# A change to a kernel

A Trainium2 kernel in raw Bass. Each change is traced through the code before it is run; then its result is given, and at the end why.

## The inputs

From the reference program:

~~~python
D_MODEL = 1024
BATCH = 1
SEQ = 256
DEPTH = 2
N_HEADS = 16
HEAD_DIM = D_MODEL // N_HEADS
N_MIXERS = 2
GRID_W = 64
NA_ROWS = 8
NA_COLS = 16
DIL_GROUPS = ((128, 1), (512, 4), (2048, 16))
N_GROUPS = len(DIL_GROUPS)
BAND_BLOCK = 128
D_FF = -(-8 * D_MODEL // (3 * 256)) * 256
RMS_EPS = 1e-6
NEG_INF = -1e30
N_A_LAYERS = (DEPTH + 1) // 2
N_B_LAYERS = DEPTH // 2
MEM_LEN = 256
EPS = 1e-6
N_NORMS = 8
D_FF_2 = 2816
RW_HEADS = 8
RW_HEAD_DIM = 64
RW_WIDTH = RW_HEADS * RW_HEAD_DIM
RW_DECAY_RANK = 64
RW_AAA_RANK = 64
RW_GATE_RANK = 128
RW_LN_EPS = 64e-5
RW_SIZES = (RW_WIDTH, RW_WIDTH, RW_WIDTH, RW_DECAY_RANK, RW_AAA_RANK, RW_GATE_RANK)
RW_IN = 3 * RW_WIDTH + RW_DECAY_RANK + RW_AAA_RANK + RW_GATE_RANK
RT_HEADS = 4
RT_KEY_DIM = 128
RT_VAL_DIM = 128
RT_WIDTH = RT_HEADS * RT_VAL_DIM
RT_CHUNK = 128
RT_ROPE_BASE = 10000.0
RT_SIZES = (RT_HEADS * RT_KEY_DIM, RT_HEADS * RT_KEY_DIM, RT_WIDTH, RT_WIDTH)
RT_IN = 2 * RT_HEADS * RT_KEY_DIM + 2 * RT_WIDTH
def setup_inputs(seed=0):
    out = dict(first_inputs(seed))
    for name, value in second_inputs(seed + 1).items():
        if name != "x":
            out[name + "_2"] = value
    return out
def setup_inputs(seed=0):
    import zlib
    import numpy as np
    out = dict(_drawn_inputs(seed))
    spreads = {}
    factors = {'mem_norm_g_2': 3.376,
     'rw_w2_2': 3.726,
     'rw_a0_2': 3.626,
     'rw_k_k_2': 2.827,
     'rw_ln_g_2': 6.831,
     'rw_ln_b_2': 6.542,
     'rt_gn_g_2': 6.495,
     'rt_gn_b_2': 6.355,
     'dsa_q_norm_g_2': 6.546,
     'dsa_kv_norm_g_2': 8.0,
     'sc_conv_b_2': 55.553}
    for name, (base, spread) in spreads.items():
        noise = np.random.default_rng([zlib.crc32(name.encode()), seed]).standard_normal(out[name].shape)
        drawn = base * np.exp(spread * noise) if base else spread * noise
        out[name] = __import__('jax').numpy.asarray(drawn.astype(out[name].dtype))
    for name, factor in factors.items():
        out[name] = (out[name] * factor).astype(out[name].dtype)
    return out
~~~

## The kernel

This version passes the check below. Parts that the changes do not touch are left out, as marked.

~~~python
from contextlib import ExitStack
import numpy as np
import concourse.bass as bass
from concourse import mybir
P = 128
D = 1024
T = 256
KT = D // P
FF = 2816
FT = FF // P
CHUNK = 2048
HEADS, HD = 16, 64
EPS = 1e-6
# ... lines 14 to 19 left out
STAGES = (
# ... lines 21 to 29 left out
NV = 0
# ... lines 31 to 49 left out
def small_parts(w):
    two = lambda a: a.reshape(2, P, 512).transpose(1, 0, 2).reshape(P, 1024)
    return {"wa2": np.concatenate([w["rw_w2_2"][0], w["rw_a2_2"][0]], axis=0), "g2": w["rw_g2_2"][0],
            "uq": two(w["dsa_w_uq_2"][0].reshape(256, 512)), "qi": two(w["dsa_w_qi_2"][0].reshape(256, 512)),
            "uk": w["dsa_w_uk_2"][0].reshape(4, P, P).transpose(1, 0, 2).reshape(P, 512),
            "uv": w["dsa_w_uv_2"][0].transpose(1, 0, 2).reshape(P, 512)}
def proj_chunks(kind):
    return {"na": 12, "ffn": FT, "dil": 36, "rwrt": 15, "xa": 6, "dsa": 9}[kind]
def out_tiles(kind):
# ... lines 59 to 65 stand in the diff
            return ctx.enter_context(nc.sbuf_tensor(name, shape, dt))
        sems = {}
# ... lines 68 to 71 left out
        NORM = {"sq": KT, "hi": KT, "lo": KT, "st": 1, "mv": 1, "rs": 1, "bc": 1, "rb": 1}
# ... lines 73 to 76 left out
        def shares(tag, group, adds):
            for n, by in adds.items():
                base[tag, n] = (f"{group}_{n}", count.get((group, n), 0))
                count[group, n] = base[tag, n][1] + by
        for s_, (kind_, _) in enumerate(stages):
# ... lines 82 to 88 stand in the diff
            return sem(base[tag, n][0] if (tag, n) in base else f"{tag}_{n}")
        def at(tag, n, value):
            return sg(tag, n), value + (base[tag, n][1] if (tag, n) in base else 0)
        xT = sb("xT", [P, KT, T])
        xh = sb("xh", [P, KT, T], F32R)
# ... lines 94 to 96 left out
        wlo = sb("wlo", [P, 3, CHUNK], F32R)
        vecs = sb("vecs", [P, NV])
        cst = sb("cst", [P, 3 * 128 + 16])
        rB = sb("rB", [P, T])
        rP = sb("rP", [P, T])
# ... lines 102 to 107 stand in the diff
        ar_at = -(-nc.sbuf_base // 64) * 64
        AR = nc.alloc_sbuf_tensor_at("AR", [P, 2 * FT, T], F32R, offset=ar_at)
        FS = (nc.sbuf_usable_end - ar_at - 16 * T * 4) // 4 // 16 * 16
        F0 = nc.alloc_sbuf_tensor_at("F0", [P, FS], F32, offset=ar_at + 16 * T * 4)
# ... lines 112 to 115 left out
        acc = [ctx.enter_context(nc.psum_tensor(f"acc{i}", [P, 512], F32)) for i in range(4)]
        pj = [ctx.enter_context(nc.psum_tensor(f"pj{i}", [P, 512], F32)) for i in range(3)]
        mb = ctx.enter_context(nc.psum_tensor("mb", [P, 512], F32))
        def v(name, k):
            return vecs[:, VCOL[name] + k:VCOL[name] + k + 1]
# ... lines 121 to 123 left out
        def arena():
            at = [0]
            def take(*shape):
                n = int(np.prod(shape))
                a = F0[:, at[0]:at[0] + n]
                at[0] += n
                assert at[0] <= FS, (at[0], FS)
                if len(shape) == 2:
                    a = a.rearrange("p (a b) -> p a b", b=shape[1])
                elif len(shape) == 3:
                    a = a.rearrange("p (a b c) -> p a b c", b=shape[1], c=shape[2])
                elif len(shape) == 4:
                    a = a.rearrange("p (a b c d) -> p a b c d", b=shape[1], c=shape[2], d=shape[3])
                return a
# ... lines 138 to 142 left out
        pj_free = sem("pj_free")
# ... lines 144 to 149 left out
        def chunk_loop(eng, w, n, body, peel=0, is_proj=False, last=False):
            g0, p0 = w.g, w.p
            for c in range(peel):
                body(c, g0 + c, (g0 + c) % 3, (g0 + c) // 3, p0 + c, (p0 + c) % 3)
            rest = n - peel
            q = max(0, (rest - 3) // 3) if last else rest // 3
            c0 = peel
            if q > 1:
                with eng.Fori(0, q) as i:
                    for j in range(3):
                        s = c0 + j
                        body(i * 3 + s, i * 3 + (g0 + s), (g0 + s) % 3, i + (g0 + s) // 3,
                             i * 3 + (p0 + s), (p0 + s) % 3)
                c0 += 3 * q
            for c in range(c0, n):
                body(c, g0 + c, (g0 + c) % 3, (g0 + c) // 3, p0 + c, (p0 + c) % 3)
            w.g += n
            if is_proj:
                w.p += n
        def mm3(o, slot, b, k_hi, k_lo, first, last, inc=None):
# ... lines 170 to 179 left out
        mid_tile = []
        split_tag = []
        def tile_fm(bank, half, slot, hs=xh, ls=xl, off=0, lofs=0):
# ... lines 183 to 185 left out
                    nc.tensor.wait_ge(*at(first_of, "lo", k + 1))
# ... lines 187 to 191 left out
        def pair_tm(bank, slot, hs=xh, ls=xl, off=0, lofs=0):
# ... lines 193 to 220 left out
        def act_hi(act, g, gs, it, c):
            if isinstance(g, int) and g + 3 >= NCH:
                return
            act.wait_ge(w_used, g + 1)
            act.wait_ge(w_raw[gs], (it + 2) * 16)
            nc.scalar.activation(whi[:, gs, :], raw[:, gs, :], ACT.Copy).then_inc(w_hi, 1)
        def dve_lo(dve, g, gs):
            if isinstance(g, int) and g + 3 >= NCH:
                return
# ... lines 230 to 237 stand in the diff
        SQ = F0[:, SQoff:SQoff + KT * T].rearrange("p (k t) -> p k t", t=T)
        def perm_view(a):
# ... lines 240 to 242 left out
        def stat_pe(pe, tag, k, src):
            pe.wait_ge(*at(tag, "sq", k + 1))
# ... lines 245 to 247 left out
            if k == KT - 1:
                x.then_inc(sg(tag, "st"), 1)
        def stats_pe(pe, tag, src=None):
            for k in range(KT):
                stat_pe(pe, tag, k, SQ if src is None else src)
        def stats_dve(dve, tag, half=1.0):
            dve.wait_ge(*at(tag, "st", 1))
            nc.vector.tensor_scalar(nt[:, 0:2], mb[:, 510:512], 1.0 / (D * half * half), EPS / (half * half),
                                    ALU.mult, ALU.add).then_inc(sg(tag, "mv"), 1)
        def stats_pool(gp, tag, rs):
            gp.wait_ge(*at(tag, "mv", 1))
            nc.gpsimd.tensor_tensor(rs, nt[:, 0:2], power[:, 0:2], ALU.pow).then_inc(sg(tag, "rs"), 1)
        def bcast_pe(pe, tag, rs):
            pe.wait_ge(*at(tag, "rs", 1))
            for t in range(2):
                last = nc.tensor.matmul(mb[:, t * P:(t + 1) * P], rs[:, t:t + 1].to_broadcast([P, P]), ident,
                                        start=True, stop=True)
            last.then_inc(sg(tag, "bc"), 1)
        def bcast_dve(dve, tag, dst):
            dve.wait_ge(*at(tag, "bc", 1))
            nc.vector.tensor_copy(dst, mb[:, 0:T]).then_inc(sg(tag, "rb"), 1)
            dve.wait_ge(*at(tag, "rb", 1))
        def pre_act(act, tag, gain, perm):
            for k in range(KT):
                if tag != "s0pre":
                    act.wait_ge(*at(tag, "x", k + 1))
                src = xT[:, k, :]
                nc.scalar.activation(SQ[:, k, :] if not perm else perm_view(SQ[:, k, :]),
                                     src if not perm else natural(src), ACT.Square).then_inc(sg(tag, "sq"), 1)
                nc.scalar.activation(xh[:, k, :] if not perm else perm_view(xh[:, k, :]),
                                     src if not perm else natural(src), ACT.Copy,
                                     scale=v(gain, k)).then_inc(sg(tag, "hi"), 1)
        def pre_lo(dve, tag, gain, perm, k):
# ... lines 281 to 283 left out
            nc.vector.scalar_tensor_tensor(f(xl[:, k, :]), n(xT[:, k, :]), v(gain, k), f(xh[:, k, :].bitcast(F32)),
                                           ALU.mult, ALU.subtract).then_inc(sg(tag, "lo"), 1)
# ... lines 286 to 299 left out
        def post_act(act, w, tag):
            for b in range(4):
# ... lines 302 to 305 left out
                nc.scalar.activation(SQ[:, 2 * b:2 * b + 2, :].rearrange("p k t -> p (k t)"), acc[b][:, :],
                                     ACT.Square).then_inc(sg(tag, "sq"), 2)
            act_phase(act, w, 1)
        def post_dve(dve, w, tag, gain, half, nxt):
            stats_dve(dve, tag, half)
            bcast_dve(dve, tag, rB[:, :])
            for k in range(KT):
# ... lines 313 to 315 left out
                nc.vector.tensor_tensor(xT[:, k, :], xT[:, k, :], tmp, ALU.add).then_inc(sg(nxt[0], "x"), 1)
                if nxt[1] and k > 0:
                    pre_lo(dve, nxt[0], nxt[1], nxt[2], k - 1)
            if nxt[1]:
# ... lines 320 to 326 stand in the diff
                pe.wait_ge(w_lo, g + 1)
                pe.wait_ge(*at(tag, ready, nk))
                for n in range(8):
                    for kk in range(2):
                        x = mm3(acc[n // 2][:, (n % 2) * T:(n % 2 + 1) * T], gs, kk * 8 + n, AR[:, k0 + kk, :],
                                AR[:, lo_at + k0 + kk, :], False, kk == 1)
                    if n == 7:
# ... lines 334 to 339 stand in the diff
                stat_pe(pe, post, 6, SQ)
                stat_pe(pe, post, 7, SQ)
                bcast_pe(pe, post, rsc[:, 0:2])
            def body(c, g, gs, it, p, ps):
                if isinstance(c, int) and c == nk // 2 - 1:
                    last_chunk(g)
                    return
                pe.wait_ge(w_lo, g + 1)
                for kk in range(2):
                    pe.wait_ge(*at(tag, ready, c * 2 + kk + 1))
                    for n in range(8):
                        if isinstance(c, int):
                            kt = 2 * c + kk
                            ah, al = AR[:, kt, :], AR[:, lo_at + kt, :]
                            first = kt == 0 and n % 2 == 0
                        else:
                            ah = AR[:, bass.ds(c * 2 + kk, 1), :]
                            al = AR[:, bass.ds(c * 2 + (kk + lo_at), 1), :]
# ... lines 358 to 367 stand in the diff
                pe.wait_ge(pj_free, p + 1)
                j = c % 3 if isinstance(c, int) else None
                tiles(c, (gs - w.g) % 3, pj[ps], gs).then_inc(w_used, 1)
                if after_chunk:
                    after_chunk.pop(0)()
            chunk_loop(pe, w, n, body, peel=min(n, len(after_chunk)), is_proj=True)
        def pair_pe(pe, w):
            tag = split_tag.pop()
            for c in range(2):
                pe.wait_ge(w_lo, w.g + c + 1)
                pe.wait_ge(pj_free, w.p + c + 1)
            for k in range(KT):
                pe.wait_ge(*at(tag, "lo", k + 1))
# ... lines 381 to 390 left out
        def attn_pe(pe, tag, units, u0, deep=2, after=lambda i: None):
            def scores(u, U):
                if u >= 2:
                    pe.wait_ge(*at(tag, "sm", u - 1))
                if "ready" in U:
                    pe.wait_ge(pj_free, 3 + U["ready"])
# ... lines 397 to 399 left out
                last.then_inc(sg(tag, "s"), 1)
# ... lines 401 to 426 left out
        def attn_dve(dve, tag, units, u0, finish, after=lambda i: None, busy=()):
# ... lines 428 to 454 left out
        def attn_act(act, tag, units, u0, finish, after=lambda i: None):
            def exps(u, U):
                act.wait_ge(*at(tag, "sm", u + 1))
                S = Sb[:, u % 2, 0:U["nk"]]
                nc.scalar.activation(S, S, ACT.Exp, bias=sm[:, u % 2:u % 2 + 1],
                                     accum_out=sm[:, 2 + u % 2:3 + u % 2]).then_inc(sg(tag, "p"), 1)
# ... lines 461 to 482 left out
        def split_out(tag, perm, o_bank=o_bank):
            def dst(a):
                return a if not perm else a.rearrange("p (l r) -> p r l", r=4)
            def src(a):
                return a if not perm else a.rearrange("p (r l) -> p r l", r=4)
            def hi(grp):
                nc.scalar.activation(dst(AR[:, grp, :]), src(o_bank(grp)), ACT.Copy).then_inc(sg(tag, "oh"), 1)
            def lo(dve):
# ... lines 491 to 497 left out
        def ffn(tag):
# ... lines 499 to 502 left out
            M = F0[:, sh + 1024:sh + 1280]
            def pe_f(pe, w):
# ... lines 505 to 511 left out
            def dve_f(dve, w):
                def body(c, g, gs, it, p, ps):
                    dve.wait_ge(w_used, g + 1)
                    nc.vector.tensor_tensor(GU.rearrange("p (a t) -> p a t", a=2),
                                            pj[ps][:, :].rearrange("p (a t) -> p a t", a=2),
                                            rP[:, None, :].to_broadcast([P, 2, T]), ALU.mult).then_inc(pj_free, 1)
                    if not isinstance(c, int) or c:
                        dve_lo(dve, g, gs)
                    dve.wait_ge(*at(tag, "th", c + 1))
                    nc.vector.scalar_tensor_tensor(A, TH, 1.0, GU[:, 0:T], ALU.add, ALU.mult)\
                        .then_inc(sg(tag, "a"), 1)
                    dve.wait_ge(*at(tag, "a", c + 1))
                    nc.vector.scalar_tensor_tensor(M, A, 0.5, GU[:, T:2 * T], ALU.mult, ALU.mult)\
                        .then_inc(sg(tag, "m"), 1)
                    dve.wait_ge(*at(tag, "hi2", c + 1))
                    nc.vector.tensor_tensor(AR[:, bass.ds(c + FT, 1), :] if not isinstance(c, int) else AR[:, c + FT, :],
                                            M, (AR[:, bass.ds(c, 1), :] if not isinstance(c, int)
                                                else AR[:, c, :]).bitcast(F32),
                                            ALU.subtract).then_inc(sg(tag, "lo2"), 1)
                chunk_loop(dve, w, FT, body, peel=2, is_proj=True)
                out_dve(dve, w, FT)
            def act_f(act, w):
                def body(c, g, gs, it, p, ps):
                    if not isinstance(c, int) or c != 1:
                        act_hi(act, g, gs, it, c)
                    if isinstance(c, int) and c == 0:
                        act_hi(act, g + 1, (g + 1) % 3, (g + 1) // 3, c)
                    act.wait_ge(pj_free, p + 4)
                    nc.scalar.activation(TH, GU[:, 0:T], ACT.Tanh, scale=0.5).then_inc(sg(tag, "th"), 1)
                    act.wait_ge(*at(tag, "m", c + 1))
                    nc.scalar.activation(AR[:, bass.ds(c, 1), :] if not isinstance(c, int) else AR[:, c, :],
                                         M, ACT.Copy).then_inc(sg(tag, "hi2"), 1)
# ... lines 544 to 549 stand in the diff
            ntr = 2 if na else 6
            QBs, KBs, VBs = ([take(ntr, T) for _ in range(2)], [take(ntr, T) for _ in range(2)],
                             [take(ntr, 2, P) for _ in range(2)])
# ... lines 553 to 568 left out
            def units_of(ps_):
                QB, KB, VB = QBs[ps_ % 2], KBs[ps_ % 2], VBs[ps_ % 2]
                out_ = []
                for hl in range(2):
                    for hp_ in range(2):
                        for t in range(2):
# ... lines 575 to 578 left out
                            if na:
                                sc = [(QB[rows, hl, tt], KB[rows, hl, :], 0, T)]
                                pv = [(VB[:, hl, j, rows], j * P) for j in range(2)]
                                nk = T
# ... lines 583 to 585 left out
                            else:
# ... lines 587 to 592 left out
                                nk = 512
# ... lines 594 to 599 left out
            def pe_f(pe, w):
# ... lines 601 to 613 left out
            def dve_f(dve, w):
                def evac(ps_, c):
# ... lines 616 to 619 left out
                    def fm(half, d, scale):
                        return nc.vector.scalar_tensor_tensor(d, bank[:, half * T:(half + 1) * T], scale, rP[:, :],
                                                              ALU.mult, ALU.mult)
# ... lines 623 to 641 left out
                nc.vector.tensor_copy(nt[:, 8:9], rsc[:, 2:3]).then_inc(sg(tag, "tab"), 1)
# ... lines 643 to 651 left out
            def act_f(act, w):
# ... lines 653 to 656 left out
            def load(sp):
                if na:
                    for i in range(4):
                        rows = slice(64 * (i % 2), 64 * (i % 2) + 64)
                        for r in range(4):
                            src = bass.AP(tensor=rpb.tensor, offset=(7 - i + r) * 31 + 15,
                                          ap=[[HEADS * 465, 64], [465, HEADS], [1, 64]])
                            sp.dma_start(NB[rows, i // 2, :, r * 64:(r + 1) * 64], src).then_inc(sg(tag, "tl"), 16)
                    sp.dma_start(MK, c_dram("na_mask")).then_inc(sg(tag, "tl"), 16)
                else:
                    sp.dma_start(DM.rearrange("p a n -> p (a n)"), c_dram("dist")).then_inc(sg(tag, "tl"), 16)
            return pe_f, dve_f, act_f, load
        def xattn(tag, kind):
# ... lines 670 to 683 stand in the diff
                          soft=lambda S, ps: nc.vector.tensor_scalar(S, ps, P ** -0.5, None, ALU.mult),
                          out=o_bank(h)[:, t * P:(t + 1) * P], grp=h, end=t == 1)
                     for h in range(XH) for t in range(2)]
            def pe_f(pe, w):
                def k_tiles(c, j, bank, slot):
                    tile_fm(bank, 0, slot, AR, AR, 16, 24)
                    return tile_fm(bank, 1, slot, AR, AR, 16, 24)
# ... lines 691 to 700 stand in the diff
                pe.wait_ge(pj_free, 3 + w.p)
                attn_pe(pe, tag, units, 0)
                out_pe(pe, w, 4, 8, tag, "od")
            def dve_f(dve, w):
                def fm(dst, scaled):
                    def body(c, g, gs, it, p, ps):
                        dve.wait_ge(w_used, g + 1)
                        src = pj[ps][:, :].rearrange("p (a t) -> p a t", a=2)
                        d = dst[:, 2 * c:2 * c + 2, :]
# ... lines 710 to 754 stand in the diff
            CQ = take(3, T)
            C2 = take(3, T)
            CK = take(T)
            WI = take(2, 8)
# ... lines 759 to 768 left out
            SC = take(2, T)
            MBs = take(2, T)
            CA = take(2, T)
            M8 = take(2, 8)
# ... lines 773 to 779 stand in the diff
            for h in range(DH):
                for t in range(2):
                    units.append(dict(
# ... lines 783 to 789 left out
            def pe_f(pe, w):
# ... lines 791 to 801 left out
                pe.wait_ge(S("sq"), 3)
# ... lines 803 to 810 left out
                pe.wait_ge(S("rs"), 1)
# ... lines 812 to 848 left out
                for h in range(DH):
                    rows = slice(64 * (h % 2), 64 * (h % 2) + 64)
                    last = nc.tensor.matmul(acc[h // 4][rows, (h // 2 % 2) * T:(h // 2 % 2 + 1) * T],
# ... lines 852 to 858 stand in the diff
                    bank = pj[w.p % 3]
                    for half in range(2):
                        i = 2 * c + half
                        src = bank[:, half * T:(half + 1) * T]
# ... lines 863 to 868 left out
                    x.then_inc(pj_free, 1)
# ... lines 870 to 875 left out
                nc.vector.tensor_scalar(nt[:, 2:4], mb[:, 510:512], 1.0 / 128, EPS, ALU.mult, ALU.add)\
                    .then_inc(S("mv"), 1)
                dve.wait_ge(S("bc"), 1)
# ... lines 879 to 906 left out
                dve.wait_ge(S("ld"), 32)
# ... lines 908 to 914 left out
                nc.vector.scalar_tensor_tensor(MBs, MBs, -1e30, CA, ALU.add, ALU.add).then_inc(S("mask"), 1)
                dve.wait_ge(S("mask"), 1)
                attn_dve(dve, tag, units, 0, lambda grp: None)
                for k in range(8):
                    kt = (k + 4) % 8
                    dve.wait_ge(S("oh"), k + 1 if k < 4 else 8)
# ... lines 921 to 927 stand in the diff
                    if c == 1:
                        act.wait_ge(pj_free, 3 + w.p)
                        for k in range(3):
                            nc.scalar.activation(C2[:, k, :], CQ[:, k, :], ACT.Square).then_inc(S("sq"), 1)
                act.wait_ge(S("q"), 3)
                for d, bank in ((QT[:, 0:2], acc[1]), (QT[:, 2:4], acc[2]), (QI[:, 0:2], acc[3]), (QI[:, 2:4], pj[0])):
                    nc.scalar.activation(d.rearrange("p a t -> p (a t)"), bank[:, :], ACT.Copy).then_inc(S("qc"), 1)
                nc.scalar.activation(CT.rearrange("p a t -> p (a t)"), mb[:, 0:T], ACT.Copy).then_inc(S("qc"), 1)
                act.wait_ge(S("ql"), 1)
                for b in range(4):
                    nc.scalar.activation(QL[:, 2 * b:2 * b + 2, :].rearrange("p a t -> p (a t)"), acc[b][:, :],
                                         ACT.Copy).then_inc(S("qlc"), 1)
# ... lines 940 to 946 left out
                def fin(grp):
                    nc.scalar.activation(OL[:, grp, :], o_bank(grp), ACT.Copy).then_inc(sg(tag, "od"), 1)
                attn_act(act, tag, units, 0, fin)
                act.wait_ge(S("cv"), 4)
                for k in range(4):
                    nc.scalar.activation(AR[:, 4 + k, :], hb[:, k, :], ACT.Copy).then_inc(S("oh"), 1)
                act.wait_ge(S("o"), 1)
# ... lines 954 to 960 stand in the diff
                act.dma_start(CA.rearrange("p a t -> p (a t)"), c_dram("causal")).then_inc(S("ld"), 16)
            return pe_f, dve_f, act_f, load
        def group_norm(dve, Y, n, sq, st, eps):
# ... lines 964 to 967 left out
            link(dve, nc.vector.tensor_tensor(sq, Y, Y, ALU.mult))
            link(dve, nc.vector.tensor_reduce(st[:, m:2 * m], sq, AXX, ALU.add))
            link(dve, nc.vector.tensor_scalar(st[:, m:2 * m], st[:, m:2 * m], 1.0 / n, eps, ALU.mult, ALU.add))
            rsqrt(dve, st[:, 0:m], st[:, m:2 * m], m, st[:, 2 * m:3 * m], st[:, 3 * m:4 * m])
# ... lines 972 to 978 stand in the diff
                if len(shape) == 2:
                    a = a.rearrange("p (a b) -> p a b", b=shape[1])
# ... lines 981 to 989 left out
            V = f(4096, 4, T)
# ... lines 991 to 1008 left out
            ST = Sb[:, :, :].rearrange("p a (b h n) -> p (a b) h n", b=2, n=C)
# ... lines 1010 to 1022 left out
            HW0, HA0 = nt[:, 8:12], nt[:, 12:16]
            SWP = f(10560, P)
            rt_stat = f(10700, 64)
            M2 = f(5120, T)
# ... lines 1027 to 1032 stand in the diff
                return slice(64 * (h % 2), 64 * (h % 2) + 64)
            def u4(bank):
                return bank[:, :].rearrange("p (a n) -> p a n", n=P)
            def pe_f(pe, w):
# ... lines 1037 to 1045 left out
                pe.wait_ge(pj_free, 3 + w.p)
                pe.wait_ge(Sx("ld"), 16 * 7)
# ... lines 1048 to 1051 left out
                rb = [pj[0], pj[1], pj[2], mb]
                for h in range(4):
# ... lines 1054 to 1057 left out
                    last.then_inc(Sx("rs"), 1)
# ... lines 1059 to 1193 left out
                for i in range(4):
                    for t in range(2):
                        last = nc.tensor.transpose(acc[2 + i // 2][:, (i % 2) * T + t * P:(i % 2) * T + (t + 1) * P],
# ... lines 1197 to 1203 stand in the diff
                dve.wait_ge(Sx("pad"), 1)
                rw_dst = [R[:, i] for i in range(4)] + [K_[:, i] for i in range(4)] + [V[:, i] for i in range(4)] \
                    + [XWG[:, 0], XWG[:, 1]]
                for c in range(15):
                    dve.wait_ge(w_used, w.g + 1)
                    bank = pj[w.p % 3]
                    for half in range(2):
                        src = bank[:, half * T:(half + 1) * T]
# ... lines 1212 to 1228 left out
                    x.then_inc(pj_free, 1)
# ... lines 1230 to 1233 left out
                dve.wait_ge(pj_free, 3 + w.p)
                dve.wait_ge(Sx("ld"), 16 * 7)
# ... lines 1236 to 1243 left out
                rb = [pj[0], pj[1], pj[2], mb]
# ... lines 1245 to 1361 left out
                for c in range(4):
# ... lines 1363 to 1374 left out
                    if c < 3:
                        dve.wait_ge(Sx("sp"), c + 1)
                        src = acc[3][:, 0:4 * C].rearrange("p (a n) -> p a n", n=C)
                        if c:
                            link(dve, nc.vector.tensor_tensor(ST[:, c, :, :], src, ST[:, c - 1, :, :], ALU.add))
                            src = ST[:, c, :, :]
# ... lines 1381 to 1397 left out
                for i in range(4):
                    Y = YF[:, i, :]
                    link(dve, nc.vector.tensor_scalar(Y, acc[2 + i // 2][:, (i % 2) * T:(i % 2 + 1) * T], v("ln_g", i),
                                                      v("ln_b", i), ALU.mult, ALU.add))
                    link(dve, nc.vector.tensor_tensor(Y, Y, V[:, i, :], ALU.add))
                    nc.vector.tensor_tensor(Y, Y, G[:, i, :], ALU.mult).then_inc(Sx("yf"), 1)
                for i in range(4):
# ... lines 1405 to 1411 stand in the diff
                act.wait_ge(pj_free, 3 + w.p)
                fl = lambda a: a.rearrange("p a t -> p (a t)")
                nc.scalar.activation(fl(TG), fl(RG), ACT.Tanh, scale=0.5).then_inc(Sx("tg"), 1)
                nc.scalar.activation(XWG[:, 1, :], XWG[:, 1, :], ACT.Tanh, scale=0.5).then_inc(Sx("sxg"), 1)
# ... lines 1416 to 1423 left out
                nc.scalar.activation(KS, KK, ACT.Square).then_inc(Sx("kks"), 1)
                act.wait_ge(Sx("h0"), 1)
                act.wait_ge(Sx("lr"), 1)
                for dst, banks, off in ((LD, (pj[0], pj[1]), HW0), (A, (acc[0], acc[1]), HA0)):
                    for i in range(4):
                        x = nc.scalar.activation(dst[:, i, :], banks[i // 2][:, (i % 2) * T:(i % 2 + 1) * T], ACT.Tanh,
                                                 scale=0.5, bias=off[:, i:i + 1])
# ... lines 1431 to 1434 left out
                for t in range(2):
                    act.wait_ge(Sx("vt"), t + 1)
                    nc.scalar.activation(TM[:, 2, t, :], acc[t][:, :], ACT.Copy).then_inc(Sx("vtc"), 1)
                act.wait_ge(Sx("L"), 1)
                nc.scalar.activation(fl(E1), fl(L), ACT.Exp).then_inc(Sx("e"), 1)
                nc.scalar.activation(fl(E2), fl(L), ACT.Exp, scale=-1.0).then_inc(Sx("e"), 1)
# ... lines 1441 to 1447 left out
                for lv in range(6):
                    for g in range(4):
                        act.wait_ge(Sx("Qp"), 4 * lv + g + 1)
                        nc.scalar.activation(AM[:, 4 * g:4 * g + 4, 3, :], u4(zb[g]), ACT.Copy).then_inc(Sx("Q"), 1)
# ... lines 1452 to 1458 stand in the diff
                    act.dma_start(dst, src).then_inc(Sx("ld"), 16)
                act.dma_start(WA2, small[:, SCOL["wa2"][0]:SCOL["wa2"][0] + 512]).then_inc(Sx("ld"), 16)
                act.dma_start(G2, small[:, SCOL["g2"][0]:SCOL["g2"][0] + 512]).then_inc(Sx("ld"), 16)
            return pe_f, dve_f, act_f, load
        from_stage = {"ffn": lambda tag, k: ffn(tag), "na": mixer, "dil": mixer, "xa": xattn, "dsa": dsa, "rwrt": rwrt}
        plan = []
        for s, (kind, idx) in enumerate(stages):
# ... lines 1466 to 1471 left out
        def _(sp):
            for k in range(KT):
                sp.dma_start(xT[:, k, :], xin[:, k, :]).then_inc(loaded, 16)
            sp.dma_start(vecs[:, :], vecs_d).then_inc(loaded, 16)
            sp.dma_start(cst[:, 0:384], consts_d[:, 0:384]).then_inc(loaded, 16)
            sp.dma_start(cst[:, 384:400], c_dram("slopes")).then_inc(loaded, 16)
            for j in range(3):
                sp.dma_start(raw[:, j, :], wstream[j, :, :]).then_inc(w_raw[j], 16)
# ... lines 1480 to 1484 left out
            for g in range(NCH // 3 * 3, NCH):
                sp.wait_ge(w_lo, g - 2)
                sp.dma_start(raw[:, g % 3, :], wstream[g, :, :]).then_inc(w_raw[g % 3], 16)
# ... lines 1488 to 1511 left out
        def _(dve):
            w = Walk()
            nc.vector.memset(nt[:, :], 0.0).then_inc(pj_free, 3)
            dve.wait_ge(pj_free, 3)
            dve.wait_ge(loaded, 16 * (KT + 3))
            pre_dve(dve, "s0pre", f"{plan[0][1]}{plan[0][2]}_pre", plan[0][1] == "dil")
            for j in range(3):
                dve.wait_ge(w_hi, j + 1)
                nc.vector.tensor_tensor(wlo[:, j, :], raw[:, j, :], whi[:, j, :].bitcast(F32),
                                        ALU.subtract).then_inc(w_lo, 1)
# ... lines 1522 to 1533 left out
        @block.gpsimd
        def _(gp):
            nc.gpsimd.memset(power[:, :], -0.5).then_inc(sem("power"), 1)
# ... lines 1537 to 1548 stand in the diff
        @block.tensor
        def _(pe):
            w = Walk()
# ... lines 1552 to 1557 left out
def extra_tiles(kind, idx, w):
    if kind == "xa":
        fm = [fm_tile(w[n][idx], h * P) for n in ("xa_wq_2", "xa_wk_2") for h in range(4)]
# ... lines 1561 to 1605 left out
def host_arrays(stages, w):
    chunks = []
    for kind, idx in stages:
# ... lines 1609 to 1613 left out
    stream = np.stack(chunks)
    cols = lambda a: np.ascontiguousarray(np.asarray(a).reshape(-1, P).T)
    gains = {}
    for kind, idx in STAGES:
        if kind == "ffn" and idx < 2:
            a = (w["norm_ffn_pre"][idx], w["norm_ffn_post"][idx])
        elif kind in ("na", "dil"):
# ... lines 1621 to 1627 left out
    gains.update(mem_g=w["mem_norm_g_2"], mu=w["rw_mu_2"][0], w0=w["rw_w0_2"][0], a0=w["rw_a0_2"][0],
                 k_k=w["rw_k_k_2"][0], k_a=w["rw_k_a_2"][0], r_k=w["rw_r_k_2"][0], ln_g=w["rw_ln_g_2"][0],
                 ln_b=w["rw_ln_b_2"][0], gn_g=w["rt_gn_g_2"][0], gn_b=w["rt_gn_b_2"][0],
                 qn=w["dsa_q_norm_g_2"][0], kvn=w["dsa_kv_norm_g_2"][0], cw0=w["sc_conv_w_2"][0, 0],
                 cw1=w["sc_conv_w_2"][0, 1], cw2=w["sc_conv_w_2"][0, 2], cb=w["sc_conv_b_2"][0])
# ... lines 1633 to 1639 stand in the diff
    return np.stack([p_[63 - q:63 - q + len(a)] for q in range(64)])
def const_tables():
# ... lines 1642 to 1682 left out
        at, n = SCOL[name]
        s[:, at:at + n] = a
    return s
def kernel(**inputs):
# ... lines 1687 to 1689 left out
    arrays = host_arrays(STAGES, w)
    nc = bacc.Bacc("TRN2", target_bir_lowering=False, num_devices=1)
# ... lines 1692 to 1698 stand in the diff
    return np.ascontiguousarray(y.transpose(1, 0, 2).reshape(D, T).T)[None]
~~~

## The check

Each version is built for the chip and then run in the instruction-level simulator with its race detector on. The run must end, and the outputs must be finite and agree with the reference within bounds. A version can fail by a data race, a semaphore race, a deadlock, NaN or inf, wrong values, a read of memory that it has not written, or a refusal by the build. The simulator fills memory that was never written with NaN and refuses most reads of bytes that still belong to an earlier tile.

## Change 1, to the kernel above

~~~diff
--- before.py
+++ after.py
@@ -59,7 +59,7 @@
     return {"na": 8, "ffn": FT, "dil": 8, "rwrt": 8, "xa": 4, "dsa": 8}[kind]
 def n_chunks(stages):
     return sum(proj_chunks(k) + out_tiles(k) // 2 for k, _ in stages)
-def build_program(nc, stages, wstream, xin, memin, vecs_d, consts_d, rpb, small, out):
+def build_program(nc, stages, wstream, xin, memin, memtok, vecs_d, consts_d, rpb, small, out):
     NCH = n_chunks(stages)
     with ExitStack() as ctx:
         def sb(name, shape, dt=F32):
@@ -82,7 +82,7 @@
             shares(f"s{s_}pre", "pre", {**NORM, "x": KT if s_ else 0})
             shares(f"s{s_}", "ffn" if kind_ == "ffn" else "attn", ADDS[kind_])
             if kind_ == "xa":
-                shares(f"s{s_}m", "mem", {**NORM, "n": KT, "ld": 16})
+                shares(f"s{s_}m", "mem", {"ld": 32, "sq": 2, "mv": 1, "rs": 1, "bc": 1, "rb": 1, "hi": KT, "lo": KT})
             shares(f"s{s_}post", "post", {"sq": KT, "st": 1, "mv": 1, "rs": 1, "bc": 1, "rb": 1, "ob": 3})
         shares("end", "pre", {"x": KT})
         def sg(tag, n):
@@ -102,6 +102,8 @@
         rsc = sb("rsc", [P, 4])
         nt = sb("nt", [P, 16])
         power = sb("power", [P, 4])
+        mn = sb("mn", [P, 8])
+        rM = sb("rM", [P, T])
         sm = sb("sm", [P, 16])
         Sb = sb("Sb", [P, 2, 512])
         PTb = sb("PTb", [P, 2, 512])
@@ -230,8 +232,11 @@
             dve.wait_ge(w_hi, g + 4)
             nc.vector.tensor_tensor(wlo[:, gs, :], raw[:, gs, :], whi[:, gs, :].bitcast(F32),
                                     ALU.subtract).then_inc(w_lo, 1)
-        def out_dve(dve, w, nk):
-            chunk_loop(dve, w, nk // 2 - 1, lambda c, g, gs, it, p, ps: dve_lo(dve, g, gs), peel=1, last=True)
+        def out_dve(dve, w, nk, beside=lambda dve, c: None):
+            def body(c, g, gs, it, p, ps):
+                dve_lo(dve, g, gs)
+                beside(dve, c)
+            chunk_loop(dve, w, nk // 2 - 1, body, peel=1, last=True)
         def act_phase(act, w, n, is_proj=False):
             chunk_loop(act, w, n, lambda c, g, gs, it, p, ps: act_hi(act, g, gs, it, c), is_proj=is_proj)
         SQoff = FS - KT * T
@@ -320,7 +325,7 @@
                 pre_lo(dve, nxt[0], nxt[1], nxt[2], KT - 1)
             dve_lo(dve, w.g, w.g % 3)
             w.g += 1
-        def out_pe(pe, w, nk, lo_at, tag, ready):
+        def out_pe(pe, w, nk, lo_at, tag, ready, beside=lambda pe, c: None):
             post = tag + "post"
             def last_chunk(g):
                 gs, k0 = g % 3, nk - 2
@@ -334,6 +339,8 @@
                         x.then_inc(w_used, 1)
                     elif n % 2:
                         x.then_inc(sg(post, "ob"), 1)
+                    if n == 3:
+                        beside(pe, "sums")
                     if n % 2 and n > 1:
                         stat_pe(pe, post, n - 3, SQ)
                         stat_pe(pe, post, n - 2, SQ)
@@ -358,10 +365,14 @@
                             first = False
                         x = mm3(acc[n // 2][:, (n % 2) * T:(n % 2 + 1) * T], gs, kk * 8 + n, ah, al, first, False)
                 x.then_inc(w_used, 1)
+                beside(pe, c)
             n = nk // 2
             chunk_loop(pe, w, n, body, peel=1, last=True)
-        def out_act(act, w, nk):
-            chunk_loop(act, w, nk // 2 - 1, lambda c, g, gs, it, p, ps: act_hi(act, g, gs, it, c), peel=1, last=True)
+        def out_act(act, w, nk, beside=lambda act, c: None):
+            def body(c, g, gs, it, p, ps):
+                act_hi(act, g, gs, it, c)
+                beside(act, c)
+            chunk_loop(act, w, nk // 2 - 1, body, peel=1, last=True)
         def proj_pe(pe, w, n, tiles):
             def body(c, g, gs, it, p, ps):
                 pe.wait_ge(w_lo, g + 1)
@@ -544,6 +555,44 @@
                 chunk_loop(act, w, FT, body, peel=2, is_proj=True)
                 out_act(act, w, FT)
             return pe_f, dve_f, act_f
+        mem_hi, mem_lo = AR[:, 16:24, :], AR[:, 24:32, :]
+        mem_raw = F0[:, 16 * T:24 * T].rearrange("p (k t) -> p k t", t=T)
+        mem_tok = F0[:, 24 * T:32 * T].rearrange("p (t n) -> p t n", n=D)
+        mem_junk = F0[:, 32 * T:40 * T].rearrange("p (t n) -> p t n", n=D)
+        mem_rs = mn[:, 0:2]
+        def mem_pe(pe, mt, c):
+            if c == 2:
+                bcast_pe(pe, mt, mem_rs)
+            if c == "sums":
+                pe.wait_ge(*at(mt, "rb", 1))
+        def mem_act(act, mt, c):
+            if c == 0:
+                act.wait_ge(*at(mt, "ld", 32))
+                for t in range(2):
+                    nc.scalar.activation(mem_junk[:, t, :], mem_tok[:, t, :], ACT.Square,
+                                         accum_out=mn[:, 2 + t:3 + t]).then_inc(sg(mt, "sq"), 1)
+            if c == 1:
+                for k in range(KT):
+                    nc.scalar.activation(mem_hi[:, k, :], mem_raw[:, k, :], ACT.Copy, scale=v("mem_g", k))\
+                        .then_inc(sg(mt, "hi"), 1)
+        def mem_dve(dve, mt, c):
+            if c == 1:
+                dve.wait_ge(*at(mt, "sq", 2))
+                nc.vector.tensor_scalar(mn[:, 4:6], mn[:, 2:4], 1.0 / D, EPS, ALU.mult, ALU.add)\
+                    .then_inc(sg(mt, "mv"), 1)
+            if c == 2:
+                for k in range(KT):
+                    dve.wait_ge(*at(mt, "hi", k + 1))
+                    nc.vector.scalar_tensor_tensor(mem_lo[:, k, :], mem_raw[:, k, :], v("mem_g", k),
+                                                   mem_hi[:, k, :].bitcast(F32), ALU.mult, ALU.subtract)\
+                        .then_inc(sg(mt, "lo"), 1)
+                bcast_dve(dve, mt, rM[:, :])
+        def mem_load(act, mt):
+            act.dma_start(mem_tok, memtok).then_inc(sg(mt, "ld"), 16)
+            act.dma_start(mem_raw, memin).then_inc(sg(mt, "ld"), 16)
+        def mem_pool(gp, mt):
+            gp.wait_ge(*at(mt, "mv", 1))
+            nc.gpsimd.tensor_tensor(mem_rs, mn[:, 4:6], power[:, 0:2], ALU.pow).then_inc(sg(mt, "rs"), 1)
         def mixer(tag, kind):
             take = arena()
             na = kind == "na"
@@ -670,14 +719,11 @@
             XH = 4
             take = arena()
             take(16, T)
-            MR = take(KT, T)
-            MS = take(KT, T)
+            take(16, T)
             Q = take(XH, T)
             Kb = take(XH, T)
             V = take(2, XH * P)
-            rM = take(T)
             hi_f, lo_f = split_out(tag, False)
-            rs = nt[:, 12:14]
             mt = tag + "m"
             units = [dict(scores=[(Q[:, h, t * P:(t + 1) * P], Kb[:, h, :], 0, T)],
                           pv=[(V[:, j, h * P:(h + 1) * P], j * P) for j in range(2)], nk=T,
@@ -691,10 +737,6 @@
                 def v_tiles(c, j, bank, slot):
                     return pair_tm(bank, slot, AR, AR, off=16, lofs=24)
                 pair_pe(pe, w)
-                mid_tile.pop()()
-                pe.wait_ge(*at(tag + "pre", "rb", 1))
-                stats_pe(pe, mt, MS)
-                bcast_pe(pe, mt, rs)
                 pe.wait_ge(*at(mt, "lo", KT))
                 proj_pe(pe, w, 2, k_tiles)
                 proj_pe(pe, w, 2, v_tiles)
@@ -710,45 +752,28 @@
                         if scaled:
                             x = nc.vector.tensor_tensor(d, src, rP[:, None, :].to_broadcast([P, 2, T]), ALU.mult)
                         else:
-                            x = nc.vector.tensor_copy(d, src)
+                            x = nc.vector.tensor_tensor(d, src, rM[:, None, :].to_broadcast([P, 2, T]), ALU.mult)
                         x.then_inc(pj_free, 1)
                         if c or not scaled:
                             dve_lo(dve, g, gs)
                     chunk_loop(dve, w, 2, body, is_proj=True)
                 fm(Q, True)
-                stats_dve(dve, mt)
-                bcast_dve(dve, mt, rM)
-                for k in range(KT):
-                    nc.vector.scalar_tensor_tensor(MR[:, k, :], MR[:, k, :], v("mem_g", k), rM, ALU.mult, ALU.mult)\
-                        .then_inc(sg(mt, "n"), 1)
-                for k in range(KT):
-                    dve.wait_ge(*at(mt, "hi", k + 1))
-                    nc.vector.tensor_tensor(AR[:, 24 + k, :], MR[:, k, :], AR[:, 16 + k, :].bitcast(F32),
-                                            ALU.subtract).then_inc(sg(mt, "lo"), 1)
                 fm(Kb, False)
                 def vbody(c, g, gs, it, p, ps):
                     dve.wait_ge(w_used, g + 1)
-                    nc.vector.tensor_copy(V[:, :, 2 * c * P:(2 * c + 2) * P],
-                                          pj[ps][:, :].rearrange("p (t n) -> p t n", t=2))\
-                        .then_inc(pj_free, 1)
+                    for t in range(2):
+                        x = nc.vector.tensor_scalar(V[:, t, 2 * c * P:(2 * c + 2) * P], pj[ps][:, t * T:(t + 1) * T],
+                                                    mem_rs[:, t:t + 1], None, ALU.mult)
+                    x.then_inc(pj_free, 1)
                     dve_lo(dve, g, gs)
                 chunk_loop(dve, w, 2, vbody, is_proj=True)
                 attn_dve(dve, tag, units, 0, lo_f(dve))
                 out_dve(dve, w, 4)
             def act_f(act, w):
-                act.wait_ge(*at(mt, "ld", 16))
-                for k in range(KT):
-                    nc.scalar.activation(MS[:, k, :], MR[:, k, :], ACT.Square).then_inc(sg(mt, "sq"), 1)
-                act_phase(act, w, 2, is_proj=True)
-                for k in range(KT):
-                    act.wait_ge(*at(mt, "n", k + 1))
-                    nc.scalar.activation(AR[:, 16 + k, :], MR[:, k, :], ACT.Copy).then_inc(sg(mt, "hi"), 1)
-                act_phase(act, w, 4, is_proj=True)
+                act_phase(act, w, 6, is_proj=True)
                 attn_act(act, tag, units, 0, hi_f)
                 out_act(act, w, 4)
-            def load(act):
-                act.dma_start(MR, memin).then_inc(sg(mt, "ld"), 16)
-            return pe_f, dve_f, act_f, load
+            return pe_f, dve_f, act_f
         def dsa(tag, kind):
             DH, TOPK = 8, 64
             take = arena()
@@ -773,7 +798,7 @@
             hb, bb, cb_ = HB[:, 0:4, :], HB[:, 4:8, :], HB[:, 8:12, :]
             dst_tiles = [CQ[:, 0], CQ[:, 1], CQ[:, 2], CK, None] + [HB[:, i] for i in range(12)] + [None]
             S = lambda n: sem(f"{tag}_{n}")
-            M = Sb[:, 0, 0:T]
+            nmt = f"s{int(tag[1:]) + 1}m"
             def ql(h):
                 return 4 * (h % 2) + h // 2
             units = []
@@ -852,7 +877,7 @@
                                             UV[:, h * 64:(h + 1) * 64], OL[:, h, :], start=True, stop=True)
                 last.then_inc(S("o"), 1)
                 pe.wait_ge(S("rdy"), 8)
-                out_pe(pe, w, 8, 8, tag, "rdy")
+                out_pe(pe, w, 8, 8, tag, "rdy", lambda pe, c: mem_pe(pe, nmt, c))
             def dve_f(dve, w):
                 for c in range(9):
                     dve.wait_ge(w_used, w.g + 1)
@@ -921,7 +946,7 @@
                     src = hb[:, kt - 4, :] if kt >= 4 else acc[kt // 2][:, (kt % 2) * T:(kt % 2 + 1) * T]
                     nc.vector.tensor_tensor(AR[:, 8 + kt, :], src, AR[:, kt, :].bitcast(F32), ALU.subtract)\
                         .then_inc(S("rdy"), 1)
-                out_dve(dve, w, 8)
+                out_dve(dve, w, 8, lambda dve, c: mem_dve(dve, nmt, c))
             def act_f(act, w):
                 for c in range(9):
                     act_phase(act, w, 1, is_proj=True)
@@ -954,7 +979,9 @@
                 for k in range(4):
                     nc.scalar.activation(AR[:, k, :], acc[k // 2][:, (k % 2) * T:(k % 2 + 1) * T], ACT.Copy)\
                         .then_inc(S("oh"), 1)
-                out_act(act, w, 8)
+                act.wait_ge(S("rdy"), 8)
+                mem_load(act, nmt)
+                out_act(act, w, 8, lambda act, c: mem_act(act, nmt, c))
             def load(act):
                 a, n = SCOL["uq"]
                 act.dma_start(SM, small[:, a:a + 3072]).then_inc(S("ld"), 16)
@@ -972,7 +999,7 @@
             return nc.vector.tensor_tensor(Y, Y, st[:, 0:m].unsqueeze(2).to_broadcast([P, m, n]), ALU.mult)
         def rwrt(tag, kind):
             RH, C = 8, 64
-            assert FS >= 21000
+            assert FS >= 20800
             def f(at, *shape):
                 n = int(np.prod(shape))
                 a = F0[:, at:at + n]
@@ -1027,6 +1054,7 @@
             YF = f(0, 4, T)
             rw_stat = AM[:, 8, 3, :]
             Sx = lambda n: sem(f"{tag}_{n}")
+            nmt = f"s{int(tag[1:]) + 1}m"
             RKs = P ** -0.5
             LAM = float(np.exp(-0.5))
             def hrows(h):
@@ -1197,7 +1225,7 @@
                                                    YP[:, t, i * P:(i + 1) * P], ident)
                 last.then_inc(Sx("yt"), 1)
                 pe.wait_ge(Sx("rdy"), 8)
-                out_pe(pe, w, 8, 8, tag, "rdy")
+                out_pe(pe, w, 8, 8, tag, "rdy", lambda pe, c: mem_pe(pe, nmt, c))
             def dve_f(dve, w):
                 nc.vector.memset(Sb[:, 0, 0:1], 0.0)
                 nc.vector.memset(Sb[:, 1, 0:1], 0.0).then_inc(Sx("pad"), 1)
@@ -1405,7 +1433,7 @@
                     dve.wait_ge(Sx("rhi"), 5 + i)
                     nc.vector.tensor_tensor(AR[:, 8 + i, :], YF[:, i, :], AR[:, i, :].bitcast(F32), ALU.subtract)\
                         .then_inc(Sx("rdy"), 1)
-                out_dve(dve, w, 8)
+                out_dve(dve, w, 8, lambda dve, c: mem_dve(dve, nmt, c))
             def act_f(act, w):
                 for c in range(15):
                     act_phase(act, w, 1, is_proj=True)
@@ -1452,7 +1480,9 @@
                 for i in range(4):
                     act.wait_ge(Sx("yf"), i + 1)
                     nc.scalar.activation(AR[:, i, :], YF[:, i, :], ACT.Copy).then_inc(Sx("rhi"), 1)
-                out_act(act, w, 8)
+                act.wait_ge(Sx("rdy"), 8)
+                mem_load(act, nmt)
+                out_act(act, w, 8, lambda act, c: mem_act(act, nmt, c))
             def load(act):
                 for dst, src in ((DEC.rearrange("p a n -> p (a n)"), c_dram("decay")), (ROC, c_dram("rot_c")),
                                  (ROS, c_dram("rot_s")), (SCANM, c_dram("scan")), (SWP, c_dram("swap"))):
@@ -1537,12 +1567,12 @@
             gp.wait_ge(sem("power"), 1)
             stats_pool(gp, "s0pre", rsc[:, 2:4])
             for s, kind, idx, fns in plan:
-                if kind == "xa":
-                    stats_pool(gp, f"s{s}m", nt[:, 12:14])
                 if kind == "dsa":
                     gp.wait_ge(sem(f"s{s}_mv"), 1)
                     nc.gpsimd.tensor_tensor(nt[:, 8:12], nt[:, 0:4], power[:, 0:4], ALU.pow)\
                         .then_inc(sem(f"s{s}_rs"), 1)
+                if kind in ("dsa", "rwrt"):
+                    mem_pool(gp, f"s{s + 1}m")
                 stats_pool(gp, f"s{s}post", rsc[:, 0:2])
                 if s + 1 < len(plan):
                     stats_pool(gp, f"s{s + 1}pre", rsc[:, 2:4])
@@ -1633,7 +1663,8 @@
     vec = np.concatenate([cols(gains[n]) for n, _ in VECS], axis=1)
     fm = lambda a: np.ascontiguousarray(a.T.reshape(KT, P, T).transpose(1, 0, 2))
     small = small_weights(w)
-    return dict(wstream=stream, xin=fm(w["x"][0]), memin=fm(w["mem_2"][0]), vecs=vec, consts=const_tables(),
+    return dict(wstream=stream, xin=fm(w["x"][0]), memin=fm(w["mem_2"][0]),
+                memtok=w["mem_2"][0].reshape(2, P, D).transpose(1, 0, 2), vecs=vec, consts=const_tables(),
                 rpb=shifted_rows(w["na_rpb"][0].reshape(-1)), small=small)
 def shifted_rows(a):
     p_ = np.concatenate([np.zeros(63, np.float32), a])
@@ -1692,7 +1723,7 @@
     aps = {n: nc.dram_tensor("in_" + n, a.shape, mybir.dt.from_np(a.dtype), kind="ExternalInput").ap()
            for n, a in arrays.items()}
     out = nc.dram_tensor("out", (P, KT, T), F32, kind="ExternalOutput").ap()
-    build_program(nc, STAGES, aps["wstream"], aps["xin"], aps["memin"], aps["vecs"], aps["consts"], aps["rpb"],
+    build_program(nc, STAGES, aps["wstream"], aps["xin"], aps["memin"], aps["memtok"], aps["vecs"], aps["consts"], aps["rpb"],
                   aps["small"], out)
     r = run_bass_kernel_spmd(nc, [{"in_" + n: a for n, a in arrays.items()}], core_ids=[0])
     y = r.results[0]["out"]
~~~

### Trace

1. Diff, in order.
   - `build_program` gains `memtok`. The "mem" semaphore group becomes ld 32, sq 2, mv, rs, bc, rb 1 each, hi and lo 8 each.
   - New SBUF: `mn` [P,8] and `rM` [P,T].
   - `out_dve`, `out_pe` and `out_act` gain a `beside` hook; `out_pe` also calls it with "sums" in the last chunk at n == 3.
   - New `mem_*` helpers use AR tiles 16..31, F0 from 16T to 40T, `mn`, `rM` and PSUM bank `mb`.
   - xattn loses its norm code, the call `mid_tile.pop()()`, two waits and its load. K and V are scaled on evacuation.
   - dsa and rwrt call the hooks; the `M` alias goes; the rwrt assert falls to 20800.
   - Pool order and the host arrays change.

2. Loop trips. For dsa and rwrt nk = 8. `out_pe` runs n = 4 with peel 1 and last=True: rest 3, q = max(0, 0) = 0, so c is the integers 0, 1, 2, then 3, which goes to `last_chunk`. `out_dve` and `out_act` run n = 3: rest 2, (2-3)//3 = -1, q = 0, c = 0, 1, 2. Every test `c == 0/1/2` therefore sees an integer and is met once.

3. Can the hooks wait in a cycle? Let the output phase start at chunk g.
   - ACT c=0: `act_hi(g)` needs w_used g+1, from PE chunk 0. It then waits for ld 32 and gives sq 1, 2.
   - ACT c=1: `act_hi(g+1)` needs w_used g+2, then gives hi 1..8.
   - DVE c=0: w_hi g+4, then w_lo for chunk g+3. DVE c=1: w_hi g+5, sq 2, then mv.
   - Pool: mv, then rs. PE after chunk 2: it has already given w_used g+3, then waits for rs and gives bc.
   - DVE c=2: w_hi g+6 from ACT c=2, which needs w_used g+3, already given. Then hi 1..8, lo 1..8, bc, rb.
   - PE last chunk: its w_lo g+4 came from DVE c=0; at n == 3 it waits for rb, which does not depend on the last chunk.
   No edge turns back.

4. Pool's program order: dsa's own mv, then the memory mv, then post, then the next pre. The engines produce these in that order. The tag `s{s+1}m` agrees with `int(tag[1:]) + 1`. `STAGES` is left out, so that each dsa or rwrt is followed by xa rests on unprinted lines.

5. Shared semaphore counts. Two DMAs give 32; ACT waits for the full 32, then base 32 plus 32 for a second xa. The Trainium skill's DMA page warns that intermediate values on a shared semaphore say nothing about which bytes landed; only the full sum is awaited here. sq 2, hi 8, lo 8 and the single steps match `shares`.

6. Aliasing. F0 begins at `ar_at + 16 * T * 4`, so F0[0] is AR tile 16. mem_hi is F0 0..8T, mem_lo 8T..16T, raw 16T..24T, tok 24T..32T, junk 32T..40T = 10240 floats. Does any overlap the operands of `out_pe`? These are AR 0..15, below F0. SQ starts at FS-2048, at least 18752, above 10240. All five memory regions are disjoint.

7. Does the DMA or mem_hi overwrite live dsa or rwrt data? ACT waits for `S("rdy"), 8` or `Sx("rdy"), 8` before `mem_load`. In rwrt the last readers of YF at F0 0 are ACT's rhi copy and the DVE subtract that gives rdy. In dsa DVE waits for oh, and hb is read by the same subtract; PE's OL and UV reads end at o, which ACT awaited. The wait closes the old reads.

8. Bank `mb`. The new bcast writes columns 0..255 with start=True, which the Trainium skill's PSUM page says clears written bits for the whole bank. Are post statistics open in columns 510..511? The first `stat_pe` is at n == 3, after "sums", so none is open. DVE's copy to rM finishes (rb) before that stat, so PE and DVE do not meet in the bank. Earlier users of mb in the stage precede rdy 8, which PE awaited.

9. Reads in xattn. PE waits for mt lo 8 before K, so both halves exist. DVE reads rM after its own rb wait. `mem_rs` as V's pointer scalar is written by Pool; DVE waited for bc, which PE gives after rs. Q at 32T..36T and Kb at 36T..40T reuse junk; DVE had awaited sq 2. V at 40T..44T is clear.

10. Values. memtok is [P,2,D] with token t*128+p, so mn[:,2+t] holds that token's sum of squares. The bcast yields rs[n] on every partition, right for K with tokens on the free axis. V has tokens on partitions: bank columns t*256..t*256+255 times rs[:,t], the old `(t n)` split. The gain is applied before the matmul and rs after it, which equals the old product. The first V write of a pair has no increment, but the Trainium skill gives VectorE a strict FIFO, and the second carries pj_free.

11. The removed `mid_tile.pop()()`. Does anything else now issue xa's pre statistics? If nothing did, DVE would stall on the pre bc, and PE's second K chunk (p = 3, needing pj_free 4) would never start. The body of `tile_fm`, directly below `mid_tile = []`, is left out. The old explicit call stood before `stats_pe(pe, mt, MS)`, where bank mb needed the pre result first. The first K chunk has p = 2 and needs pj_free 3, met at start, and its w_lo came from the previous post stage, so a pop inside that tile could run. No printed line shows a stall.

12. Removed waits: pre rb guarded mb against memory statistics that are gone, and attention still waits for `pj_free, 3 + w.p`, after DVE's Q work.

13. Operands and space. `mn` and `rM` take 32 + 1024 bytes, so FS falls by about 264 floats and the assert by 200. The full sum cannot be formed from the printed lines. Pool touches SBUF only; ScalarE writes AR as F32R with a pointer scale, as xh is written. `M = Sb[:, 0, 0:T]` has no printed use in dsa.

14. Weighing. No fault is established. The riskiest new access is the bcast into `mb` amid the output phase, closed by `pe.wait_ge(*at(mt, "rb", 1))` before the first stat. The remaining doubt is the deferred call of step 11, whose failure would be a hang. The forecast is a pass.

Verdict before the run: it passes the check (chance of passing: 77 in 100).

### Result

The version passed the check. It also gave the right result on a Trainium2 chip.

## Why change 1 passed

A near version failed with a data race:

~~~text
PsumBankConflict: PSUM bank conflict (core 0): PE WRITE(mb) and the earlier DVE READ(mb) both use PSUM bank 7, partitions 0-31, and nothing orders them: the earlier instruction is DVE instruction #1296 and engine PE is only synchronized with DVE instructions through #1286.
Prior Instruction I-4811 : DVE TensorCopy wait:S[mem_bc]>=1 out=[dt.float32@rM_set:[[256, 128], [1, 256]]] in=[dt.float32@mb_set:[[512, 128], [1, 256]]]  update:S[mem_rb]++1
[cut]
~~~

From that version to this one:

~~~diff
--- before.py
+++ after.py
@@ -340,4 +340,6 @@
                     elif n % 2:
                         x.then_inc(sg(post, "ob"), 1)
+                    if n == 3:
+                        beside(pe, "sums")
                     if n % 2 and n > 1:
                         stat_pe(pe, post, n - 3, SQ)
@@ -562,4 +564,6 @@
             if c == 2:
                 bcast_pe(pe, mt, mem_rs)
+            if c == "sums":
+                pe.wait_ge(*at(mt, "rb", 1))
         def mem_act(act, mt, c):
             if c == 0:
~~~

The weakest place is bank `mb` in the last output chunk. `bcast_dve` copies `mb[:, 0:T]` to `rM`, and soon afterwards PE starts the post statistics, which `stats_dve` reads from `mb[:, 510:512]`. The columns differ, but the bank is the same.

In this version `beside(pe, "sums")` runs at `n == 3`, before the first `stat_pe`, and makes PE execute `pe.wait_ge(*at(mt, "rb", 1))`. The copy increments `rb`, so its read has ended before PE writes there.

The near version lacks only this call and this wait. Its message names DVE #1296, the `TensorCopy` from `mb_set` to `rM_set` that updates `mem_rb`. PE was ordered only with DVE through #1286. The PE instruction is cut from the message; it is likely the first post statistics matmul.

The rule is in the PSUM page and the message: two engines must be ordered per bank and quadrant, even at disjoint columns. The page reports `PSUM_COLLISION` and mostly wrong read data when a TensorE write and a VectorE read overlap. The near version on a chip is not run.

The trace in hindsight. The forecast was right. Step 8 decided it: it names the bank, the first `stat_pe`, and the "sums" call with the `rb` wait before it; that call and that wait are what the near version lacks.

Step 1 is false in "two waits": xattn loses four printed `wait_ge` lines, for pre `rb`, `hi`, `ld` and `n`. The verdict did not rest on that count.

Step 4 rested on the left-out `STAGES`, step 11 on the left-out body of `tile_fm`, and step 13 on a space sum that cannot be formed. The pass settles for this input that pre statistics are still issued, that no hang follows and that the build fits. Step 10 took completion of the first V write from FIFO order; the page states only the queue's order, though the run raised no race there.

To carry over. When a side computation is moved into a phase that later writes the same PSUM bank, check that the writing engine waits for the other engine's last read of that bank, even if the columns are disjoint.
